# A change to a kernel

A Trainium2 kernel in Tile. Each change is traced through the code before it is run; then its result is given, and at the end why.

## The inputs

From the reference program:

~~~python
D_MODEL = 1024
BATCH = 1
SEQ = 512
DEPTH = 2
PLE_DIM = 256
EPS = 1e-6
MLA_HEADS = 4
MLA_Q_RANK = 384
MLA_KV_RANK = 256
MLA_NOPE = 128
MLA_ROPE = 64
MLA_V = 128
MLA_WIDTH = MLA_HEADS * MLA_V
ROPE_THETA = 10000.0
Q_BLOCK = 128
GLA_HEADS = 4
GLA_DK = 64
GLA_DV = 128
GLA_WIDTH = GLA_HEADS * GLA_DV
GLA_GATE_RANK = 16
GLA_TAU = 16.0
GLA_CHUNK = 64
D_MIX = MLA_WIDTH + GLA_WIDTH
IN_SPLITS = (
    MLA_Q_RANK,
    MLA_KV_RANK,
    MLA_ROPE,
    MLA_WIDTH,
    GLA_HEADS * GLA_DK,
    GLA_HEADS * GLA_DK,
    GLA_WIDTH,
    GLA_GATE_RANK,
    GLA_GATE_RANK,
    GLA_WIDTH,
)
D_IN = sum(IN_SPLITS)
HEAD_DIM = 64
N_ATTN_HEADS = 8
ATTN_WIDTH = N_ATTN_HEADS * HEAD_DIM
DILATED_PATTERNS = ((128, 1), (512, 4), (2048, 16))
NEG_INF = -1e30
N_DELTA_HEADS = 4
DELTA_DK = 128
DELTA_DV = 128
DELTA_K_WIDTH = N_DELTA_HEADS * DELTA_DK
DELTA_V_WIDTH = N_DELTA_HEADS * DELTA_DV
DELTA_CONV = 4
DELTA_CHUNK = 64
MIX_WIDTH = ATTN_WIDTH + DELTA_V_WIDTH
D_FF = 2816
def setup_inputs(seed=0):
    out = dict(first_inputs(seed))
    for name, value in second_inputs(seed + 1).items():
        if name != "x":
            out[name + "_2"] = value
    return out
def setup_inputs(seed=0):
    import zlib
    import numpy as np
    out = dict(_drawn_inputs(seed))
    spreads = {}
    factors = {'mla_q_norm': 8.0, 'mla_kv_norm': 8.0, 'ple_norm': 5.507, 'ffn_conv_b_2': 4.492}
    for name, (base, spread) in spreads.items():
        noise = np.random.default_rng([zlib.crc32(name.encode()), seed]).standard_normal(out[name].shape)
        drawn = base * np.exp(spread * noise) if base else spread * noise
        out[name] = __import__('jax').numpy.asarray(drawn.astype(out[name].dtype))
    for name, factor in factors.items():
        out[name] = (out[name] * factor).astype(out[name].dtype)
    return out
~~~

## The kernel

This version passes the check below. Parts that the changes do not touch are left out, as marked.

~~~python
from contextlib import ExitStack
import numpy as np
import concourse.bass as bass
import concourse.tile as tile
from concourse import mybir
F32 = mybir.dt.float32
F32R = mybir.dt.float32r
I32 = mybir.dt.int32
AF = mybir.ActivationFunctionType
ALU = mybir.AluOpType
AX = mybir.AxisListType
PSUM = bass.MemoryType.PSUM
DRAM = bass.MemoryType.DRAM
P = 128
SEQ = 512
NT = SEQ // P
D = 1024
KT = D // P
EPS = 1e-6
LAYERS = 2
# ... lines 21 to 23 left out
WR, WH, NRT = 2, 4, 4
# ... lines 25 to 32 left out
    same = (r[:, None] // 64) == (r[None, :] // 64)
    f = np.float32
    ident = np.eye(P, dtype=f)
# ... lines 36 to 46 left out
    eye16 = np.broadcast_to(np.eye(16, dtype=f), (P, 16, 16))
    ib, jb = i % 64, np.arange(64)[None, :]
    m16 = (ib // 32 == jb // 32) & (ib % 32 >= 16) & (jb % 32 < 16)
    m32 = (ib >= 32) & (jb < 32)
# ... lines 51 to 80 left out
def body(ctx, tc, a, out, plan, n1=LAYERS, n2=LAYERS, dbg=None):
# ... lines 82 to 84 left out
    def pool(name, stack, bufs=1, **kw):
        return stack.enter_context(tc.tile_pool(name=name, bufs=bufs, reuse_waits="tile", **kw))
# ... lines 87 to 91 left out
    sml = pool("sml", ctx, bufs=4)
    wk = pool("wk", ctx, bufs=2)
    dr = ctx.enter_context(tc.tile_pool(name="dr", bufs=2, space=DRAM))
    psum = ctx.enter_context(tc.tile_pool(name="psum", bufs=1, space=PSUM))
    banks, turn = {}, {}
    def deal(**roles):
        banks.clear()
        banks.update(roles)
    def bank(role):
        b = banks[role]
        i = turn[role] = (turn.get(role, -1) + 1) % len(b)
        return psum.tile([P, 512], F32, tag=f"b{b[i]}", name=f"ps_{role}")
    deal(mm=(0, 1, 2, 3), tr=(4, 5, 6, 7))
    ident = base.tile([P, P], F32, name="ident")
    powm = base.tile([P, 4], F32, name="powm")
    nc.gpsimd.memset(powm, -0.5)
    ones = base.tile([P, 4], F32, name="ones")
    nc.gpsimd.memset(ones, 1.0)
    off = [0]
    lead = [0]
    def take(n, pick):
# ... lines 113 to 115 left out
        with tc.high_priority(offset=lead[0]):
# ... lines 117 to 119 left out
            lo = wts.tile([P, 1024], F32R, tag="wl", name="wl", bufs=WH)
# ... lines 121 to 123 left out
    def take_n(name, l, cols, kts):
        c = len(cols)
        g = max(1, 1024 // c)
        res = []
        for i in range(0, len(kts), g):
            ks = kts[i:i + g]
            def pick(I, ks=ks):
                w = I[name][l][:, cols]
                return np.concatenate([w[k * P:(k + 1) * P] for k in ks], 1)
            hi, lo = take(c * len(ks), pick)
            for j in range(len(ks)):
                res.append((hi[:, j * c:(j + 1) * c], lo[:, j * c:(j + 1) * c]))
        return res
    def take_t(name, l, colsets, kt):
# ... lines 138 to 141 left out
        hi, lo = take(P * kt * len(colsets), pick)
        res = []
        for i in range(len(colsets)):
            res.append([(hi[:, (i * kt + k) * P:(i * kt + k + 1) * P],
                         lo[:, (i * kt + k) * P:(i * kt + k + 1) * P]) for k in range(kt)])
        return res
    def mm3(ps, l, r, start, stop):
        nc.tensor.matmul(ps, l[0], r[0], start=start, stop=False)
        nc.tensor.matmul(ps, l[0], r[1], start=False, stop=False)
        nc.tensor.matmul(ps, l[1], r[0], start=False, stop=stop)
    def cut(pair, sl):
        return pair[0][:, sl], pair[1][:, sl]
    def tsl(t, n=P):
        return slice(t * n, (t + 1) * n)
    def v4(ap):
        return ap.rearrange("p (t c) -> p t c", t=NT)
    def mid(ap, n):
        return ap.unsqueeze(1).to_broadcast([ap.shape[0], n, ap.shape[1]])
    def end(ap, n):
        return ap.unsqueeze(2).to_broadcast([P, ap.shape[1], n])
    late = []
    def flush():
# ... lines 164 to 169 stand in the diff
            pss = [bank("mm") for _ in range(NT)]
            for k in range(nk):
                for t in range(NT):
                    mm3(pss[t][:, :c], cut(xk[k], tsl(t)), w[k], k == 0, k == nk - 1)
            for t in range(NT):
                evac(t, pss[t])
            return
        for t in range(NT):
# ... lines 178 to 183 stand in the diff
            if t in then:
                then[t]()
    def t_out(w, xk, evac):
        nk = len(w)
# ... lines 188 to 193 stand in the diff
        pss = []
        banks["first"] = (0, 1, 2, 4)
        for t in range(NT):
            ps = bank("first")
            for k in range(KT):
                mm3(ps[:, :c], cut(xk[k], tsl(t)), w[k], k == 0, k == KT - 1)
            if late:
                late.pop(0)()
            if t in then:
                then[t]()
            pss.append(ps)
        return pss
    def t_out_halves(ws, xk):
        pss = [bank("mm") for _ in ws]
        for hf in range(2):
            sl = slice(hf * 256, hf * 256 + 256)
            for w, ps in zip(ws, pss):
                for k in range(len(w)):
                    mm3(ps[:, sl], w[k], cut(xk[k], sl), k == 0, k == len(w) - 1)
                flush()
        return pss
    def split(src, hi, lo):
        nc.scalar.copy(hi, src)
        nc.vector.tensor_tensor(lo, src, hi.bitcast(F32), ALU.subtract)
    def split_scaled(src, s, hi, lo):
        nc.scalar.activation(hi, src, AF.Copy, scale=s)
        nc.vector.scalar_tensor_tensor(lo, src, s, hi.bitcast(F32), ALU.mult, ALU.subtract)
    def flip(src, n=NT, role="tr", w=P):
        ps = bank(role)
        for j in range(n):
            nc.tensor.transpose(ps[:w, tsl(j)], src[:, tsl(j, w)], ident)
        return ps
    def rstd(ss, w, inv_n, pl=sml, bufs=4):
        r = pl.tile([P, 4], F32, tag="rstd", name="rstd", bufs=bufs)
        nc.gpsimd.tensor_scalar(r[:, :w], ss, inv_n, EPS, ALU.mult, ALU.add)
        r2 = sml.tile([P, 4], F32, tag="rstd2", name="rstd2")
        nc.gpsimd.tensor_tensor(r2[:, :w], r[:, :w], powm[:, :w], ALU.pow)
        return r2
    def sumsq(src, junk):
        ss = sml.tile([P, 1], F32, tag="ss", name="ss")
        nc.scalar.activation(junk, src, AF.Square, accum_out=ss)
        return ss
    H0, H1 = slice(0, 512), slice(512, 1024)
    def rstd2(halves, junk):
        ss = sml.tile([P, 2], F32, tag="ss2", name="ss2")
# ... lines 239 to 242 left out
        r2 = sml.tile([P, 1], F32, tag="r2o", name="r2o")
# ... lines 244 to 254 left out
    def act_tiles():
        xh = [acts.tile([P, 4, SEQ], F32R, tag="xh", name="xh", bufs=2) for _ in range(2)]
        xl = [acts.tile([P, 4, SEQ], F32R, tag="xl", name="xl", bufs=2) for _ in range(2)]
        return xh, xl
# ... lines 259 to 262 left out
    def klist(xt):
        xh, xl = xt
        return [(xh[k // 4][:, k % 4], xl[k // 4][:, k % 4]) for k in range(KT)]
    def norm_t(halves, gain, t, xt, pl=wk, bufs=2, r=None):
# ... lines 267 to 278 left out
    def tmp(n=512):
        return wk.tile([P, 512], F32, tag="th", name="th")[:, :n]
# ... lines 281 to 284 left out
        sv = src.rearrange("p h (s d) -> p h s d", s=2)
# ... lines 286 to 290 left out
        nc.scalar.activation(th, src, AF.Tanh, scale=0.5)
        nc.vector.scalar_tensor_tensor(dst, th, 1.0, src, ALU.add, ALU.mult)
    def heads(ap, h=4):
        return ap.rearrange("p (h d) -> p h d", h=h)
# ... lines 295 to 362 left out
    def layer1(l, xt, xd, CS, SN, cst, pss):
        scan, diag2, icst1, amask = cst
        lead[0] = 15
        xk = klist(xt)
# ... lines 367 to 374 left out
            def gt(tag, n):
                return pc.tile([P, SEQ], F32, tag=tag, name=tag, bufs=n)
# ... lines 377 to 468 left out
                S = pc.tile([P, 8, P], F32, tag="S", name="S", bufs=1)
# ... lines 470 to 483 left out
                    nc.tensor.matmul(o[:, tsl(t)], gs[h]["A"][:, t], gv[:, t, tsl(h)], start=t == 0, stop=False)
# ... lines 485 to 492 left out
                ss = sml.tile([P, 4], F32, tag="ss4", name="ss4")
# ... lines 494 to 627 left out
                    mx = sml.tile([P, 1], F32, tag="mx", name="mx")
                    nc.vector.tensor_reduce(mx, s, AX.X, ALU.max, negate=True)
                    e = pa.tile([P, 512], F32, tag="e", name="e", bufs=EB)
                    ls = sml.tile([P, 1], F32, tag="ls", name="ls")
# ... lines 632 to 646 left out
            def values(h, hf, pp):
                sl = slice(hf * 256, hf * 256 + 256)
                o = bank("o")[:, :256]
                for j in range(NT):
                    mm3(o, (vm[0][:, j, tsl(h)], vm[1][:, j, tsl(h)]), (pp[0][:, j], pp[1][:, j]), j == 0, j == NT - 1)
                y = pa.tile([P, 256], F32, tag="y", name="y", bufs=2)
                nc.vector.tensor_tensor(y, o, sga[:, h, sl], ALU.mult)
                split(y, yt[0][0][:, h, sl], yt[1][0][:, h, sl])
# ... lines 655 to 666 left out
        with ExitStack() as co:
# ... lines 668 to 673 left out
            for c in range(2):
                w = take_n("w_out", l, np.arange(c * 512, c * 512 + 512), range(KT))
                def ev(t, ps, c=c):
                    xs = x[:, t, c * 512:c * 512 + 512]
                    nc.vector.tensor_tensor(xs, ps, xs, ALU.add)
                    if c == 1:
                        with tc.high_priority(offset=0):
                            norm_t(two(x[:, t]), g, t, x2)
# ... lines 682 to 688 left out
            last = l == LAYERS - 1
# ... lines 690 to 693 left out
            for c in range(2):
                w = take_n("w_ple_gate", l, np.arange(c * 512, c * 512 + 512), range(KT))
                def ev(t, ps, c=c):
# ... lines 697 to 720 left out
    def block2(xt, xd, pss):
        with ExitStack() as c2:
# ... lines 723 to 727 left out
            for l in range(LAYERS):
                p_ = b2.tile([P, PAR2], F32, name=f"par2_{l}")
                nc.sync.dma_start(p_, a["par2"][l])
                par.append(p_)
                r_ = b2.tile([P, ROW2], F32, name=f"row2_{l}")
                nc.sync.dma_start(r_, a["row2"][l:l + 1, :].partition_broadcast(P))
                row.append(r_)
            dA = [dr.tile([P, 4, 256], F32, name=f"dA{l}", bufs=1) for l in range(LAYERS)]
            dT = [[dr.tile([P, 4, 256], F32, name=f"dT{l}{i}", bufs=1) for i in range(2)] for l in range(LAYERS)]
            zt = tmp()
            nc.gpsimd.memset(zt, 0.0)
            for l in range(n2):
                for d in dT[l]:
                    for g in range(2):
                        nc.sync.dma_start(d[:, 2 * g:2 * g + 2], zt.rearrange("p (h c) -> p h c", h=2))
            for l in range(n2):
                yk, mix0 = mix2(l, rt, xt, par[l], row[l], dA[l], dT[l], pss)
                xt, xd, pss = ffn2(l, rt, xd, par[l], yk, mix0)
        return xd
    def mix2(l, rt, xt, par, row, dA, dT, pss):
        lead[0] = 50
        xk = klist(xt)
# ... lines 750 to 756 stand in the diff
            def cc(n):
                return cst2[:, CST2[n][0]:CST2[n][0] + CST2[n][1]]
# ... lines 759 to 765 stand in the diff
                return ap.rearrange("p h t -> p (h t)")
            F, B = slice(0, 64), slice(64, 128)
            HF = (F, B)
            def b64(ap):
                return ap.rearrange("p (n c) -> p n c", c=64)
            d_gain, a_log, dt_b = row[:, 0:128], row[:, 128:132], row[:, 132:136]
            half_w = pm.tile([P, 48], F32, name="half_w")
            nc.vector.tensor_scalar(half_w, par[:, 0:48], 0.5, None, ALU.mult)
            banks["mm"] = (0, 1, 2, 4, 5, 6, 7)
            z = [rt() for _ in range(NT)]
            bb, aa = s16("bb"), s16("aa")
            for j in range(2):
                def ev(t, ps, j=j):
                    zs, th = z[t][:, tsl(j, 256)], tmp(256)
                    hs = slice(2 * j, 2 * j + 2)
                    silu2(ps[:, :256], th if j else zs, 256)
                    if j == 0:
                        nc.vector.scalar_tensor_tensor(heads(zs, 2), heads(zs, 2), 0.5, mid(d_gain, 2), ALU.mult, ALU.mult)
                        nc.vector.tensor_copy(bb[:, hs, t], ps[:, 256:258])
                        nc.vector.tensor_copy(aa[:, hs, t], ps[:, 258:260])
                        return
                    for i in range(2):
# ... lines 788 to 791 left out
                        nc.vector.tensor_copy(aa[o, hs, t], ps[i, 258:260])
                if j == 0:
                    for t in range(NT):
                        ev(t, pss[t])
                else:
                    n_out(z_w(l, j), xk, 260, ev)
            banks["mm"] = (0, 1, 2)
            beta, sp, e1, graw = s16("beta"), s16("sp"), s16("e1"), s16("graw")
            nc.scalar.activation(beta, bb, AF.Tanh, scale=0.5)
            nc.vector.tensor_scalar(beta, beta, 0.5, 0.5, ALU.mult, ALU.add)
            nc.vector.tensor_tensor(aa, aa, end(dt_b, NT), ALU.add)
            nc.scalar.activation(e1, aa, AF.Abs)
            nc.scalar.activation(e1, e1, AF.Exp, scale=-1.0)
            nc.scalar.activation(e1, e1, AF.Ln, bias=1.0)
            nc.vector.tensor_scalar(sp, aa, 0.0, None, ALU.max)
            nc.vector.tensor_tensor(sp, sp, e1, ALU.add)
            ea = pm.tile([P, 4], F32, name="ea")
            nc.scalar.activation(ea, a_log, AF.Exp)
            nc.vector.tensor_scalar(ea, ea, -1.0, None, ALU.mult)
            nc.vector.tensor_tensor(graw, sp, end(ea, NT), ALU.mult)
# ... lines 812 to 832 stand in the diff
            def chunks(ap):
                return ap.rearrange("p (t u c) -> p t u c", t=NT, u=2)
            def conv_silu_(m, ps, dst):
                acc = gt("cv", 5)
                nc.scalar.activation(acc, ps, AF.Copy, scale=half_w[:, 4 * m + 3:4 * m + 4])
                for j in range(1, 4):
                    nc.vector.scalar_tensor_tensor(acc[:, j:], ps[:, :SEQ - j], half_w[:, 4 * m + 3 - j:4 * m + 4 - j],
                                                   acc[:, j:], ALU.mult, ALU.add)
                th = tmp()
                nc.scalar.activation(th, acc, AF.Tanh)
                if m % 4 < 2:
                    nc.vector.scalar_tensor_tensor(dst, th, 1.0, acc, ALU.add, ALU.mult)
                else:
                    for u in range(2):
                        nc.vector.scalar_tensor_tensor(chunks(dst)[:, :, 1 - u], chunks(th)[:, :, u], 1.0,
                                                       chunks(acc)[:, :, u], ALU.add, ALU.mult)
            def dn(m, dst):
                w, = take_t("w_in_2", l, [o_[3] + np.arange(m * P, m * P + P)], KT)
                t_out(w, xk, lambda ps: conv_silu(m, ps, dst))
            low = {"A": 0, "qT": 0, "ET": 1, "kN": 1}
            def set4(tag, dt_=F32):
                if tag in low:
                    return op_tile(low[tag], tag, dt_)
                return pm.tile([P, 4, SEQ], dt_, tag=tag, name=tag, bufs=1)
            def rows(ap):
                return [ap[:, i] for i in range(4)]
# ... lines 859 to 866 stand in the diff
            def k_rows(h):
                nc.scalar.copy(kN[h], flip(kT[h]))
                sq = tmp()
                for t in range(NT):
                    nc.scalar.activation(sq[:, tsl(t)], kN[h][:, tsl(t)], AF.Square, accum_out=ssk[:, h, t:t + 1])
                rk = rstd(ssk[:, h], 4, 1.0)
# ... lines 873 to 883 stand in the diff
                    for p in HF:
# ... lines 885 to 930 stand in the diff
                        nc.tensor.matmul(ps[p, tsl(t, 64)], chunks(kT[h])[:, t, u], chunks(qT[h])[:, t, u],
                                         start=True, stop=True)
                for u, p in enumerate(HF):
                    nc.vector.tensor_tensor(chunks(ET_[p, h])[:, :, u], b64(ps[p]), b64(E[p, h // 2, tsl(h % 2, 256)]),
                                            ALU.mult)
# ... lines 936 to 1004 stand in the diff
                        for t in range(NT):
                            for p, b in zip(HF, ps):
# ... lines 1007 to 1013 stand in the diff
                        for j in range(2):
                            nc.scalar.activation(chunks(wT_[:, 2 * g + j])[:, :, u], b64(ps[:, tsl(j, 256)]), AF.Copy,
# ... lines 1016 to 1123 stand in the diff
                    mm3(ps, cut(klist(yt)[k], tsl(t)), wo[k], k == 0, k == KT - 1)
                nc.scalar.copy(mix0[t], ps)
            units = []
# ... lines 1127 to 1156 stand in the diff
            dbg(f"y2{l}", yt[0][0].bitcast(F32), [P, 4, SEQ])
            dbg(f"y2d{l}", yt[0][1].bitcast(F32), [P, 4, SEQ])
        return klist(yt), mix0
    PART = (14, 8)
    def ffn2(l, rt, xd, par, yk, mix0):
        with ExitStack() as cf:
            pf = pool(f"pf{l}", cf)
            deal(mm=(0, 1, 2, 3), tr=(4, 5, 6, 7))
            lead[0] = 80
# ... lines 1166 to 1171 left out
            def add_norm(t, m, g, src, dst):
                xs = pf.tile([P, D], F32, tag="xs", name="xs", bufs=2)
                nc.sync.dma_start(xs, src[:, t])
                r = rstd2(m, [tmp(), tmp()])
# ... lines 1176 to 1180 left out
            def ev(t, ps):
                m = [mix0[t], half()]
                nc.scalar.copy(m[1], ps)
                with tc.high_priority(offset=80):
                    add_norm(t, m, g1, xd, xm)
                    norm_t(m, g2, t, x2)
            n_out(take_n("w_out_2", l, np.arange(512, 1024), range(KT)), yk, 512, ev)
            xk = klist(x2)
            lead[0] = 5
            w0, b0 = 48, 48 + 132
            def conv(m, ps):
                acc = rt()
                nc.scalar.activation(acc, ps, AF.Identity, scale=par[:, w0 + 3 * m + 2:w0 + 3 * m + 3],
                                     bias=par[:, b0 + m:b0 + m + 1])
# ... lines 1195 to 1201 left out
            last = l == n2 - 1
            x3 = xo = pss = None
            for part, npair in enumerate(PART):
                hid = klist(act_tiles()) if part == 0 else []
                while len(hid) < npair:
                    hid.append((pf.tile([P, SEQ], F32R, tag="hh", name="hh", bufs=8),
# ... lines 1208 to 1230 left out
                for c in range(2):
                    w = take_n("ffn_w_out_2", l, np.arange(c * 512, c * 512 + 512), range(done, done + npair))
                    def ev(t, ps, c=c, part=part):
                        if part == 0:
                            nc.scalar.copy(fp[t][c], ps)
                            return
                        nc.vector.tensor_tensor(fp[t][c], fp[t][c], ps, ALU.add)
                        if c == 1:
                            with tc.high_priority(offset=40):
                                add_norm(t, fp[t], g3, xm, out if last else xo)
                                if not last:
                                    norm_t(fp[t], g4, t, x3)
# ... lines 1243 to 1296 left out
~~~

## The check

Each version is built for the chip and then run in the instruction-level simulator with its race detector on. The run must end, and the outputs must be finite and agree with the reference within bounds. A version can fail by a data race, a semaphore race, a deadlock, NaN or inf, wrong values, a read of memory that it has not written, or a refusal by the build. The simulator fills memory that was never written with NaN and refuses most reads of bytes that still belong to an earlier tile. Tile gives a tile its slot at its first write; tiles of one tag take their slots in the order in which the code first writes them, while other ready work may be reordered; a deadlock over slots is found when the kernel is built. The race detector takes semaphore waits and drains, with what follows from them, as order. Queue order serves between TensorE's matmuls and transposes, except in the row-tile case below; on another engine it does not order a compute instruction's write after an earlier compute instruction's read, whatever the distance. It also counts as data races, when nothing orders them, two engines on one PSUM bank and 32-partition quadrant, reads included; two matmuls from different row tiles of one tiling mode into one bank and quadrant; and two Pool instructions in which different Q7 cores both read or both write the same 16 partitions, the cores being counted from each operand's start partition. A wait on an engine's compute instruction covers its earlier compute instructions. Most reads of SBUF or PSUM bytes last written under another tensor's name are refused, padding included.

## Change 1, to the kernel above

~~~diff
--- before.py
+++ after.py
@@ -164,6 +164,21 @@
         with tc.high_priority(offset=0):
             while late:
                 late.pop(0)()
+    steps = []
+    def later(n, fn):
+        steps.append([n, fn])
+    def tick():
+        for s in steps:
+            s[0] -= 1
+        while True:
+            due = [s for s in steps if s[0] <= 0]
+            if not due:
+                return
+            steps.remove(due[0])
+            due[0][1]()
+    def settle():
+        while steps:
+            tick()
     def n_out(w, xk, c, evac, k_outer=False, then={}):
         nk = len(w)
         if k_outer:
@@ -178,6 +193,7 @@
             ps = bank("mm")
             for k in range(nk):
                 mm3(ps[:, :c], cut(xk[k], tsl(t)), w[k], k == 0, k == nk - 1)
+                tick()
             if late:
                 late.pop(0)()
             evac(t, ps)
@@ -188,6 +204,7 @@
         ps = bank("mm")
         for k in range(nk):
             mm3(ps, w[k], xk[k], k == 0, k == nk - 1)
+            tick()
         flush()
         evac(ps)
     def first(w, xk, c, then={}):
@@ -750,7 +767,8 @@
         rng, o_ = rng2, o2
         with ExitStack() as cm:
             pm = pool(f"pm{l}", cm)
-            deal(mm=(0, 1, 2), tr=(3,), d=(4, 5, 6, 7), pv=(4,), qv=(5,), dS=(6, 7), po=(5,),
+            cm.enter_context(tc.manual_schedule(engines={mybir.EngineType.PE}))
+            deal(mm=(0, 1, 2), tr=(3,), d=(4, 5, 6, 7), pv=(4,), qv=(5,), dS=(6, 7), po=(3,),
                  s=(0, 1, 4), pt=(2, 5), o=(3,), mo=(6, 7))
             cst2 = pm.tile([P, CONSTS["cst2"].shape[1]], F32, name="cst2")
             nc.sync.dma_start(cst2, a["cst2"])
@@ -759,7 +777,7 @@
             def gt(tag, n):
                 return pm.tile([P, SEQ], F32, tag=tag, name=tag, bufs=n)
             def dt():
-                return gt("dt", 6)
+                return gt("dt", 8)
             def s16(nm):
                 return pm.tile([P, 4, NT], F32, name=nm)
             def f16(ap):
@@ -812,21 +830,23 @@
             ngraw = s16("ngraw")
             nc.vector.tensor_scalar(ngraw, graw, -1.0, None, ALU.mult)
             decl = pm.tile([P, 4, NT, 2], F32, name="decl")
-            ps = bank("d")
-            nc.tensor.matmul(ps[:, 0:16], cc("tri"), f16(graw), start=True, stop=True)
-            nc.tensor.matmul(ps[:, 16:32], cc("same"), f16(graw), start=True, stop=True)
-            pd = ps[:, 32:64].rearrange("p (h t u) -> p h t u", h=4, u=2)
-            for u in range(2):
-                for g in range(2):
-                    hs = slice(2 * g, 2 * g + 2)
-                    nc.tensor.matmul(pd[:, hs, :, u ^ g], cc("same")[:, 64 * u:64 * u + 1].to_broadcast([P, P]),
-                                     graw[:, hs], start=True, stop=True)
             kd, eg = s16("kd"), s16("eg")
-            nc.vector.tensor_copy(f16(eg), ps[:, 0:16])
-            nc.vector.tensor_tensor(f16(kd), ps[:, 16:32], f16(eg), ALU.subtract)
-            nc.scalar.activation(kd, kd, AF.Exp)
-            nc.scalar.activation(eg, eg, AF.Exp)
-            nc.scalar.activation(decl, pd, AF.Exp)
+            def decays():
+                ps = bank("d")
+                nc.tensor.matmul(ps[:, 0:16], cc("tri"), f16(graw), start=True, stop=True)
+                nc.tensor.matmul(ps[:, 16:32], cc("same"), f16(graw), start=True, stop=True)
+                pd = ps[:, 32:64].rearrange("p (h t u) -> p h t u", h=4, u=2)
+                for u in range(2):
+                    for g in range(2):
+                        hs = slice(2 * g, 2 * g + 2)
+                        nc.tensor.matmul(pd[:, hs, :, u ^ g], cc("same")[:, 64 * u:64 * u + 1].to_broadcast([P, P]),
+                                         graw[:, hs], start=True, stop=True)
+                nc.vector.tensor_copy(f16(eg), ps[:, 0:16])
+                nc.vector.tensor_tensor(f16(kd), ps[:, 16:32], f16(eg), ALU.subtract)
+                nc.scalar.activation(kd, kd, AF.Exp)
+                nc.scalar.activation(eg, eg, AF.Exp)
+                nc.scalar.activation(decl, pd, AF.Exp)
+            later(6, decays)
             def conv_silu(m, ps, dst):
                 with tc.high_priority(offset=0):
                     conv_silu_(m, ps, dst)
@@ -859,8 +879,8 @@
             wT_, ET_, kN, qT = set4("A"), set4("ET"), rows(set4("kN")), rows(set4("qT"))
             nc.gpsimd.memset(ET_, 0.0)
             kT = rows(set4("kT"))
-            A = pm.tile([P, 2, SEQ], F32, name="A")
-            E = pm.tile([P, 2, SEQ], F32, name="E")
+            EA = set4("lo")
+            E, A = EA[:, 0:2], EA[:, 2:4]
             ssk, ssq = s16("ssk"), s16("ssq")
             sv, sa, sk = s16("sv"), s16("sa"), s16("sk")
             cq, cq2 = s16("cq"), s16("cq2")
@@ -873,11 +893,16 @@
                 nc.vector.tensor_tensor(sv[:, h], beta[:, h], rk[:, :4], ALU.mult)
                 nc.vector.tensor_tensor(sa[:, h], sv[:, h], rk[:, :4], ALU.mult)
                 nc.vector.tensor_tensor(sk[:, h], sa[:, h], eg[:, h], ALU.mult)
-            for h in range(4):
-                dn(4 + h, kT[h])
-                late.append(lambda h=h: k_rows(h))
+            def k_heads():
+                for h in range(4):
+                    dn(4 + h, kT[h])
+                    later(10, lambda h=h: k_rows(h))
+                    if h % 2:
+                        later(2 if h == 1 else 1, lambda g=h // 2: log_decays(g))
+                        later(11, lambda g=h // 2: k_scores(g))
             tri = cc("tri")
-            for g in range(2):
+            dk = [None, None]
+            def log_decays(g):
                 M = bank("d")
                 for i in range(8):
                     h, t, o = 2 * g + i // NT, i % NT, M[:, tsl(i, 64)]
@@ -885,46 +910,47 @@
                         nc.tensor.matmul(o[p], ngraw[:, h, t:t + 1].to_broadcast([P, 64]), tri[:, p], start=True, stop=False)
                     for p in HF:
                         nc.tensor.matmul(o[p], tri[:, p], graw[:, h, t:t + 1].to_broadcast([P, 64]), start=False, stop=True)
-                d = dt()
+                dk[g] = d = dt()
                 nc.vector.tensor_tensor(b64(d), b64(M), mid(cc("mask_ls"), 8), ALU.add)
                 nc.vector.scalar_tensor_tensor(b64(E[:, g]), b64(M), -1.0, mid(cc("mask_u"), 8), ALU.mult, ALU.add)
-                flush()
                 nc.scalar.activation(d, d, AF.Exp)
                 nc.scalar.activation(E[:, g], E[:, g], AF.Exp)
-                G = bank("d")
+            def k_scores(g):
+                G, d = bank("d"), dk[g]
                 for i in range(8):
                     for p in HF:
                         kc = chunks(kT[2 * g + i // NT])[:, i % NT, HF.index(p)]
                         nc.tensor.matmul(G[p, tsl(i, 64)], kc, kc, start=True, stop=True)
                 nc.vector.tensor_tensor(d, d, G, ALU.mult)
                 nc.vector.tensor_tensor(b64(A[:, g]), b64(d), end(f16(sa[:, 2 * g:2 * g + 2]), 64), ALU.mult)
-                nc.scalar.dma_start(dA[:, 2 * g:2 * g + 2], A[:, g].rearrange("p (h c) -> p h c", h=2))
+                nc.sync.dma_start(dA[:, 2 * g:2 * g + 2], A[:, g].rearrange("p (h c) -> p h c", h=2))
+                if g:
+                    invert()
             def diag(d, u):
                 row_ = 4 * 256
                 return bass.AP(d.tensor, d.offset + 16 * (u * row_ + u % 4), [[64, 16], [row_, 16], [1, 16]])
-            LR = dt().rearrange("p (b r c) -> p b r c", b=2, r=16)
-            Lb, Rb = LR[:, 0], LR[:, 1]
-            for u in range(8):
-                nc.scalar.dma_start(Lb[16 * u:16 * u + 16], diag(dA, u))
-            nc.sync.dma_start(Rb, a["eye16"])
-            tmpb = tmp(256).rearrange("p (r c) -> p r c", r=16)
-            for j in range(15):
-                n = 15 - j
-                tv = tmpb[:, :n, :j + 1]
-                nc.vector.tensor_tensor(tv, Lb[:, j + 1:, j:j + 1].to_broadcast([P, n, j + 1]),
-                                        Rb[:, j:j + 1, :j + 1].to_broadcast([P, n, j + 1]), ALU.mult)
-                nc.vector.tensor_tensor(Rb[:, j + 1:, :j + 1], Rb[:, j + 1:, :j + 1], tv, ALU.subtract)
-            nc.vector.tensor_copy(Lb, Rb.rearrange("p r c -> p c r"))
-            for u in range(8):
-                nc.scalar.dma_start(diag(dT[0], u), Rb[16 * u:16 * u + 16])
-                nc.scalar.dma_start(diag(dT[1], u), Lb[16 * u:16 * u + 16])
+            def invert():
+                LR = dt().rearrange("p (b r c) -> p b r c", b=2, r=16)
+                Lb, Rb = LR[:, 0], LR[:, 1]
+                for u in range(8):
+                    nc.sync.dma_start(Lb[16 * u:16 * u + 16], diag(dA, u))
+                nc.sync.dma_start(Rb, a["eye16"])
+                tmpb = tmp(256).rearrange("p (r c) -> p r c", r=16)
+                for j in range(15):
+                    n = 15 - j
+                    tv = tmpb[:, :n, :j + 1]
+                    nc.vector.tensor_tensor(tv, Lb[:, j + 1:, j:j + 1].to_broadcast([P, n, j + 1]),
+                                            Rb[:, j:j + 1, :j + 1].to_broadcast([P, n, j + 1]), ALU.mult)
+                    nc.vector.tensor_tensor(Rb[:, j + 1:, :j + 1], Rb[:, j + 1:, :j + 1], tv, ALU.subtract)
+                nc.vector.tensor_copy(Lb, Rb.rearrange("p r c -> p c r"))
+                for d, b in zip(dT, (Rb, Lb)):
+                    for u in range(8):
+                        nc.sync.dma_start(diag(d, u), b[16 * u:16 * u + 16])
+                merge_start()
             def q_rows(h):
-                sq = tmp()
-                nc.scalar.activation(sq, qT[h], AF.Square)
-                ps = bank("tr")
+                sq, ps = tmp(), flip(qT[h])
                 for t in range(NT):
-                    nc.tensor.matmul(ps[:, t:t + 1], sq[:, tsl(t)], ones[:, 0:1], start=True, stop=True)
-                nc.vector.tensor_copy(ssq[:, h], ps[:, 0:NT])
+                    nc.scalar.activation(sq[:, tsl(t)], ps[:, tsl(t)], AF.Square, accum_out=ssq[:, h, t:t + 1])
                 ps = bank("tr")[:, :256]
                 for t in range(NT):
                     for u, p in enumerate(HF):
@@ -936,69 +962,68 @@
                 rq = rstd(ssq[:, h], 4, 1.0)
                 nc.vector.tensor_scalar(cq[:, h], rq[:, :4], float(P ** -0.5), None, ALU.mult)
                 nc.vector.tensor_tensor(cq2[:, h], cq[:, h], cq[:, h], ALU.mult)
-            for h in range(4):
-                dn(h, qT[h])
-                late.append(lambda h=h: q_rows(h))
             vs = rows(set4("vs"))
-            for h in range(4):
-                vT = gt("cv", 5)
-                dn(8 + h, vT)
-                late.append(lambda h=h, vT=vT: nc.vector.tensor_tensor(v4(vs[h]), v4(flip(vT)), end(sv[:, h], P), ALU.mult))
-            lead[0] = 30
             aqT = pm.tile([P, 4, SEQ], F32, name="aqT")
             akT = pm.tile([P, 4, SEQ], F32, name="akT")
             av = pm.tile([P, NT, SEQ], F32, name="av")
             cs2 = gt("cs", 1)
             nc.sync.dma_start(cs2, a["rope"])
             cos, sin = v4(cs2[:, 0:256]), v4(cs2[:, 256:512])
-            for i, dst, s in ((0, aqT, 0.125), (1, akT, 1.0)):
-                def ev(t, ps, dst=dst, s=s):
+            w_v = []
+            def ev_a(dst, s):
+                def ev(t, ps):
                     r = gt("cv", 5)
                     rope(heads(ps, 8), cos[:, t], sin[:, t], heads(r, 8))
-                    nc.scalar.activation(dst[:, :, tsl(t)], v4(flip(r)), AF.Copy, scale=s)
-                n_out(take_n("w_in_2", l, rng(i), range(KT)), xk, 512, ev)
-            w_v = take_n("w_in_2", l, rng(2), range(KT))
+                    def turned():
+                        nc.scalar.activation(dst[:, :, tsl(t)], v4(flip(r)), AF.Copy, scale=s)
+                        if dst is akT and t == NT - 1:
+                            operands()
+                    later(7, turned)
+                return ev
             def v_rows(t, role="mm"):
                 ps = bank(role)
                 for k in range(KT):
                     mm3(ps, cut(xk[k], tsl(t)), w_v[k], k == 0, k == KT - 1)
-                flush()
+                    tick()
                 nc.scalar.copy(av[:, t], ps)
-            for t in range(2):
-                v_rows(t)
-            yt = act_tiles()
             def halves(f):
                 ps = bank("d"), bank("d")
                 for i in range(8):
                     for p, b in zip(HF, ps):
                         f(i, p, b)
                 return tuple(zip(HF, ps))
-            def merges():
-                uN = pm.tile([P, NT, SEQ], F32, tag="kT", name="uN", bufs=1)
+            uN = []
+            def merge_start():
+                uN.append(pm.tile([P, NT, SEQ], F32, tag="kT", name="uN", bufs=1))
                 for g in range(2):
-                    T, TT = dt(), dt()
-                    for x, d in ((T, dT[0]), (TT, dT[1])):
-                        nc.scalar.dma_start(x.rearrange("p (h c) -> p h c", h=2), d[:, 2 * g:2 * g + 2])
-                    As = dt(), dt()
-                    for A_, m in zip(As, ("m16", "m32")):
-                        nc.gpsimd.tensor_tensor(b64(A_), b64(A[:, g]), mid(cc(m), 8), ALU.mult)
-                    for A_ in As:
-                        if A_ is As[1]:
-                            for j in range(2):
-                                ps = bank("d")
-                                for t in range(NT):
-                                    nc.tensor.transpose(ps[F, tsl(t)], TT[:, tsl(NT * j + t, 64)], ident)
-                                for u, p in enumerate(HF):
-                                    nc.scalar.copy(b64(T[p, tsl(j, 256)]), chunks(ps[F])[:, :, u])
-                        X = dt()
-                        for p, ps in halves(lambda i, p, b: nc.tensor.matmul(
-                                b[p, tsl(i, 64)], A_[p, tsl(i, 64)], TT[p, tsl(i, 64)], start=True, stop=True)):
-                            nc.scalar.copy(X[p], ps[p])
-                        for p, ps in halves(lambda i, p, b: nc.tensor.matmul(
-                                b[p, tsl(i, 64)], T[p, tsl(i, 64)], X[p, tsl(i, 64)], start=True, stop=True)):
-                            nc.vector.tensor_tensor(TT[p], TT[p], ps[p], ALU.subtract)
-                    Tk = dt()
+                    merge(g, 46 + 2 * g)
+            def merge(g, wait):
+                T, TT = dt(), dt()
+                for x, d in ((T, dT[0]), (TT, dT[1])):
+                    nc.sync.dma_start(x.rearrange("p (h c) -> p h c", h=2), d[:, 2 * g:2 * g + 2])
+                X, Tk = dt(), dt()
+                As = Tk, A[:, g]
+                for A_, m in zip(As, ("m16", "m32")):
+                    nc.gpsimd.tensor_tensor(b64(A_), b64(A[:, g]), mid(cc(m), 8), ALU.mult)
+                def left(A_):
+                    for p, ps in halves(lambda i, p, b: nc.tensor.matmul(
+                            b[p, tsl(i, 64)], A_[p, tsl(i, 64)], TT[p, tsl(i, 64)], start=True, stop=True)):
+                        nc.scalar.copy(X[p], ps[p])
+                def right():
+                    for p, ps in halves(lambda i, p, b: nc.tensor.matmul(
+                            b[p, tsl(i, 64)], T[p, tsl(i, 64)], X[p, tsl(i, 64)], start=True, stop=True)):
+                        nc.vector.tensor_tensor(TT[p], TT[p], ps[p], ALU.subtract)
+                def turn():
+                    for j in range(2):
+                        ps = bank("d")
+                        for t in range(NT):
+                            nc.tensor.transpose(ps[F, tsl(t)], TT[:, tsl(NT * j + t, 64)], ident)
+                        for u, p in enumerate(HF):
+                            nc.scalar.copy(b64(T[p, tsl(j, 256)]), chunks(ps[F])[:, :, u])
+                def last():
+                    right()
                     nc.vector.tensor_tensor(b64(Tk), b64(TT), end(f16(sk[:, 2 * g:2 * g + 2]), 64), ALU.mult)
+                def values_():
                     for j in range(2):
                         h = 2 * g + j
                         ps = bank("d"), bank("d")
@@ -1007,7 +1032,8 @@
                                 nc.tensor.matmul(b[p, tsl(t)], TT[p, tsl(NT * j + t, 64)], vs[h][p, tsl(t)],
                                                  start=True, stop=True)
                         for p, b in zip(HF, ps):
-                            nc.scalar.copy(uN[p, :, tsl(h)], v4(b[p]))
+                            nc.scalar.copy(uN[0][p, :, tsl(h)], v4(b[p]))
+                def keys():
                     for u, (p, ps) in enumerate(halves(lambda i, p, b: nc.tensor.matmul(
                             b[:, tsl(i, 64)], kN[2 * g + i // NT][p, tsl(i % NT)], Tk[p, tsl(i, 64)],
                             start=True, stop=True))):
@@ -1016,108 +1042,147 @@
                                                  scale=-1.0)
                     for h in (2 * g, 2 * g + 1):
                         nc.vector.tensor_tensor(v4(kN[h]), v4(kN[h]), end(kd[:, h], P), ALU.mult)
-                S = pm.tile([P, 4, P], F32, tag="S", name="S", bufs=3)
-                nc.gpsimd.memset(S, 0.0)
-                order = [(g, 2 * g + j) for j in range(2) for g in range(2)]
-                for t in range(NT):
-                    vn = gt("vn", 2)
-                    qv = bank("qv")
-                    for u in range(2):
-                        pv = bank("pv")
-                        for x, ps in ((wT_, pv), (None, qv)):
-                            for g, h in order:
-                                xh = qT[h] if x is None else x[:, h]
-                                nc.tensor.matmul(ps[HF[u ^ g], tsl(h)], chunks(xh)[:, t, u ^ g], S[:, h],
-                                                 start=True, stop=True)
-                            if x is not None:
-                                for g in range(2):
-                                    p, c = HF[u ^ g], tsl(g, 256)
-                                    nc.vector.tensor_tensor(vn[p, c], uN[p, t, c], pv[p, c], ALU.add)
-                        if 2 * t + u < 7:
-                            S_ = pm.tile([P, 4, P], F32, tag="S", name="S", bufs=3)
-                            nc.gpsimd.tensor_tensor(S_, S, end(decl[:, :, t, u], P), ALU.mult)
-                            dS = bank("dS"), bank("dS")
-                            for g, h in order:
-                                p = HF[u ^ g]
-                                nc.tensor.matmul(dS[g][:, tsl(h % 2)], kN[h][p, tsl(t)], vn[p, tsl(h)], start=True, stop=True)
-                            for g in range(2):
-                                Sg = S_[:, 2 * g:2 * g + 2]
-                                nc.vector.tensor_tensor(Sg, Sg, heads(dS[g][:, :256], 2), ALU.add)
-                            S = S_
-                    oN = uN[:, t]
-                    nc.vector.tensor_tensor(v4(oN), v4(qv), end(eg[:, :, t], P), ALU.mult)
-                    po = bank("po")
-                    for h in range(4):
-                        nc.tensor.matmul(po[:, tsl(h)], ET_[:, h, tsl(t)], vn[:, tsl(h)], start=True, stop=True)
-                    nc.vector.tensor_tensor(oN, oN, po, ALU.add)
-                    sq = dt()
-                    nc.scalar.activation(sq, oN, AF.Square)
-                    ss = sml.tile([P, 4], F32, tag="ss4", name="ss4")
-                    nc.vector.tensor_reduce(ss, v4(sq), AX.X, ALU.add)
-                    nc.vector.tensor_tensor(ss, ss, cq2[:, :, t], ALU.mult)
-                    r = rstd(ss, 4, 1.0 / P)
-                    r2 = sml.tile([P, 4], F32, tag="r2", name="r2")
-                    nc.vector.tensor_tensor(r2, r[:, :4], cq[:, :, t], ALU.mult)
-                    nc.vector.tensor_tensor(v4(oN), v4(oN), end(r2, P), ALU.mult)
-                    nc.vector.tensor_tensor(oN, oN, z[t], ALU.mult)
-                return uN
-            with tc.high_priority(offset=600):
-                oN = merges()
-            qe, qo = set4("A", F32R), set4("qT", F32R)
-            ke, ko, kl = set4("kN", F32R), set4("ET", F32R), set4("vs", F32R)
-            for own, oth, qx, kx in ((F, B, qe, ke), (B, F, qo, ko)):
-                nc.scalar.copy(kx[own], akT[own])
-                nc.sync.dma_start(kx[oth].bitcast(F32), kx[own].bitcast(F32))
-                nc.vector.tensor_tensor(kl[own], akT[own], kx[own].bitcast(F32), ALU.subtract)
-                nc.scalar.copy(qx[own], aqT[own])
-                nc.vector.tensor_tensor(qx[oth], aqT[own], qx[own].bitcast(F32), ALU.subtract)
+                    if g:
+                        later(3, scan_start)
+                for i, fn in enumerate((lambda: left(As[0]), right, turn, lambda: left(As[1]), last, values_, keys)):
+                    later(wait + 4 * i, fn)
+            order = [(g, 2 * g + j) for j in range(2) for g in range(2)]
+            Ss, vns, qvs = [], [], []
+            def state():
+                Ss.append(pm.tile([P, 4, P], F32, tag="S", name="S", bufs=3))
+                return Ss[-1]
+            def scan_start():
+                nc.gpsimd.memset(state(), 0.0)
+                chunk(0)
+            def chunk(n):
+                t, u = n // 2, n % 2
+                if u == 0:
+                    vns.append(gt("vn", 3))
+                    qvs.append(bank("qv"))
+                vn, qv, pv, S = vns[t], qvs[t], bank("pv"), Ss[n]
+                for g, h in order:
+                    nc.tensor.matmul(pv[HF[u ^ g], tsl(h)], chunks(wT_[:, h])[:, t, u ^ g], S[:, h], start=True, stop=True)
+                for g in range(2):
+                    p, c = HF[u ^ g], tsl(g, 256)
+                    nc.vector.tensor_tensor(vn[p, c], uN[0][p, t, c], pv[p, c], ALU.add)
+                for g, h in order:
+                    nc.tensor.matmul(qv[HF[u ^ g], tsl(h)], chunks(qT[h])[:, t, u ^ g], S[:, h], start=True, stop=True)
+                if n < 7:
+                    nc.gpsimd.tensor_tensor(state(), S, end(decl[:, :, t, u], P), ALU.mult)
+                    later(2, lambda: update(n))
+                else:
+                    later(4, lambda: delta_norm(NT - 1))
+                if u:
+                    nc.vector.tensor_tensor(v4(uN[0][:, t]), v4(qv), end(eg[:, :, t], P), ALU.mult)
+            def update(n):
+                t, u = n // 2, n % 2
+                vn, S_ = vns[t], Ss[n + 1]
+                dS = bank("dS"), bank("dS")
+                for g, h in order:
+                    p = HF[u ^ g]
+                    nc.tensor.matmul(dS[g][:, tsl(h % 2)], kN[h][p, tsl(t)], vn[p, tsl(h)], start=True, stop=True)
+                for g in range(2):
+                    Sg = S_[:, 2 * g:2 * g + 2]
+                    nc.vector.tensor_tensor(Sg, Sg, heads(dS[g][:, :256], 2), ALU.add)
+                if u == 0 and t:
+                    delta_norm(t - 1)
+                later(3, lambda: chunk(n + 1))
+            def delta_norm(t):
+                oN = uN[0][:, t]
+                po = bank("po")
+                for h in range(4):
+                    nc.tensor.matmul(po[:, tsl(h)], ET_[:, h, tsl(t)], vns[t][:, tsl(h)], start=True, stop=True)
+                nc.vector.tensor_tensor(oN, oN, po, ALU.add)
+                sq = dt()
+                nc.scalar.activation(sq, oN, AF.Square)
+                ss = sml.tile([P, 4], F32, tag="ss4", name="ss4")
+                nc.vector.tensor_reduce(ss, v4(sq), AX.X, ALU.add)
+                nc.vector.tensor_tensor(ss, ss, cq2[:, :, t], ALU.mult)
+                r = rstd(ss, 4, 1.0 / P)
+                r2 = sml.tile([P, 4], F32, tag="r2", name="r2")
+                nc.vector.tensor_tensor(r2, r[:, :4], cq[:, :, t], ALU.mult)
+                nc.vector.tensor_tensor(v4(oN), v4(oN), end(r2, P), ALU.mult)
+                nc.vector.tensor_tensor(oN, oN, z[t], ALU.mult)
+                if t == NT - 1:
+                    operands()
             def delta_out(t):
-                ps = flip(oN[:, t], role="po")
+                ps = flip(uN[0][:, t], role="po")
                 yh, yl = yt[0][1][:, :, tsl(t)], yt[1][1][:, :, tsl(t)]
                 split(v4(ps)[:, 0:2], yh[:, 0:2], yl[:, 0:2])
                 for i, o in (HF, HF[::-1]):
                     split(v4(ps)[:, 2:4, i], yh[:, 2:4, o], yl[:, 2:4, o])
+            qs, ks = [], []
+            ready = []
+            def operands():
+                ready.append(1)
+                if len(ready) < 2:
+                    return
+                qs.extend([set4("A", F32R), set4("qT", F32R)])
+                ks.extend([(set4("kN", F32R), set4("vs", F32R)), (set4("ET", F32R), set4("lo", F32R))])
+                for own, oth, qx, (kx, lx) in ((F, B, qs[0], ks[0]), (B, F, qs[1], ks[1])):
+                    nc.scalar.copy(kx[own], akT[own])
+                    nc.sync.dma_start(kx[oth].bitcast(F32), kx[own].bitcast(F32))
+                    nc.vector.tensor_tensor(lx[own], akT[own], kx[own].bitcast(F32), ALU.subtract)
+                    nc.sync.dma_start(lx[oth].bitcast(F32), lx[own].bitcast(F32))
+                    nc.scalar.copy(qx[own], aqT[own])
+                    nc.vector.tensor_tensor(qx[oth], aqT[own], qx[own].bitcast(F32), ALU.subtract)
+            yt = []
+            k_heads()
+            for h in range(4):
+                dn(h, qT[h])
+                later(10, lambda h=h: q_rows(h))
+            for h in range(4):
+                vT = gt("cv", 5)
+                dn(8 + h, vT)
+                later(10, lambda h=h, vT=vT: nc.vector.tensor_tensor(v4(vs[h]), v4(flip(vT)), end(sv[:, h], P), ALU.mult))
+            lead[0] = 30
+            n_out(take_n("w_in_2", l, rng(0), range(KT)), xk, 512, ev_a(aqT, 0.125))
+            n_out(take_n("w_in_2", l, rng(1), range(KT)), xk, 512, ev_a(akT, 1.0))
+            w_v.extend(take_n("w_in_2", l, rng(2), range(KT)))
+            for t in range(NT):
+                v_rows(t)
+            settle()
+            yt.extend(act_tiles())
             lead[0] = 5
             lnc = gt("cs", 1)
             nc.sync.dma_start(lnc, a["lnc"])
             wo = []
             mix0 = [rt() for _ in range(NT)]
-            def scores(qt, hs, ls):
+            def scores(qt, hs):
                 with tc.high_priority(offset=0):
-                    return scores_(qt, hs, ls)
-            def scores_(qt, hs, ls):
+                    return scores_(qt, hs)
+            def scores_(qt, hs):
                 n = (qt + 1) * P
                 w = max(n, 256)
                 s = bank("s")
-                e = gt("dt", 6)
+                e = gt("dt", 8)
                 for i, h in enumerate(hs):
-                    own = (F, B)[h % 2]
-                    qx, kx = ((qe, ke), (qo, ko))[h % 2]
-                    q_, o_s = qx[:, h // 2, tsl(qt)], s[:, i * w:(i + 1) * w]
+                    kx, lx = ks[h % 2]
+                    q_, o_s = qs[h % 2][:, h // 2, tsl(qt)], s[:, i * w:(i + 1) * w]
                     nc.tensor.matmul(o_s, q_, kx[:, h // 2, :w], start=True, stop=False)
-                    nc.tensor.matmul(o_s, q_[own], kl[own, h // 2, :w], start=False, stop=True)
+                    nc.tensor.matmul(o_s, q_, lx[:, h // 2, :w], start=False, stop=True)
                     mx = sml.tile([P, 1], F32, tag="mx2", name="mx2", bufs=6)
+                    sm = sml.tile([P, 1], F32, tag="sm2", name="sm2", bufs=6)
                     eh = e[:, i * n:(i + 1) * n]
                     nc.vector.tensor_tensor_reduce(out=eh, in0=s[:, i * w:i * w + n], in1=lnc[:, SEQ - n:], op0=ALU.add,
                                                    op1=ALU.min, scale=-1.0, scalar=3e38, accum_out=mx)
-                    nc.scalar.activation(eh, eh, AF.Exp, scale=-1.0, bias=mx, accum_out=ls[:, h:h + 1])
+                    nc.scalar.activation(eh, eh, AF.Exp, scale=-1.0, bias=mx, accum_out=sm)
+                    nc.vector.reciprocal(sm, sm)
+                    nc.vector.tensor_scalar(eh, eh, sm, None, ALU.mult)
                 return e
             def weigh(qt, hs, e):
                 n = (qt + 1) * P * len(hs)
                 p_ = gt("cv", 5)
                 nc.scalar.copy(p_[:, :n], flip(e, n // P, role="pt")[:, :n])
                 return p_
-            def values(qt, hs, p_, o):
-                for i, h in enumerate(hs):
-                    for j in range(qt + 1):
-                        nc.tensor.matmul(o[:, tsl(h, 64)], p_[:, tsl(i * (qt + 1) + j)], av[:, j, tsl(h, 64)],
+            def values(qt, pair, o):
+                c = qt + 1
+                for j in range(c):
+                    for h, p_, i in pair:
+                        nc.tensor.matmul(o[tsl(h % 2, 64), tsl(h // 2)], av[:, j, tsl(h, 64)], p_[:, tsl(i * c + j)],
                                          start=j == 0, stop=j == qt)
-            def finish(qt, ls, o):
-                nc.vector.reciprocal(ls, ls)
-                y = gt("y", 2)
-                nc.vector.tensor_tensor(heads(y, 8), heads(o, 8), end(ls, 64), ALU.mult)
-                ps = flip(y, role="pt")
-                split(v4(ps), yt[0][0][:, :, tsl(qt)], yt[1][0][:, :, tsl(qt)])
+            def finish(qt, o):
+                split(v4(o), yt[0][0][:, :, tsl(qt)], yt[1][0][:, :, tsl(qt)])
             def project(t):
                 ps = bank("mo")
                 for k in range(KT):
@@ -1127,30 +1192,30 @@
             for qt in range(NT):
                 g = 2 if qt < 2 else 1
                 units += [(qt, tuple(range(h, h + g)), h + g == 8) for h in range(0, 8, g)]
-            st, per = {}, {}
-            D1, D2, IW = 2, 5, 9
-            IV = [2 + 2 * i for i in range(NT - 2)]
-            IO = range(6, 6 + 4)
+            st, per, pend = {}, {}, []
+            D1, D2, IW = 3, 5, 0
+            IO = range(2, 2 + NT)
             for i in range(len(units) + D2):
                 if i < len(units):
                     qt, hs, _ = units[i]
-                    if qt not in per:
-                        per[qt] = (sml.tile([P, 8], F32, tag="ls8", name="ls8", bufs=2), bank("o"))
-                    st[i] = scores(qt, hs, per[qt][0])
+                    st[i] = scores(qt, hs)
                 if 0 <= i - D1 < len(units):
                     qt, hs, _ = units[i - D1]
                     st[i - D1] = weigh(qt, hs, st[i - D1])
-                if i in IV:
-                    v_rows(2 + IV.index(i), "mo")
                 if i == IW:
                     wo.extend(take_n("w_out_2", l, np.arange(512), range(KT)))
                 if i in IO:
                     delta_out(IO.index(i))
                 if i - D2 >= 0:
                     qt, hs, end_ = units[i - D2]
-                    values(qt, hs, st[i - D2], per[qt][1])
+                    pend.extend((h, st[i - D2], j) for j, h in enumerate(hs))
+                    if len(pend) == 2:
+                        if qt not in per:
+                            per[qt] = bank("o")
+                        values(qt, pend, per[qt])
+                        pend.clear()
                     if end_:
-                        finish(qt, *per[qt])
+                        finish(qt, per[qt])
                         if qt:
                             project(qt - 1)
             project(NT - 1)
~~~

### Trace

1. The hunks in order.
- `steps`, `later`, `tick` and `settle` form a countdown queue at trace time. `tick()` is added per k in `n_out` and `t_out`.
- `mix2` gains `tc.manual_schedule` for PE, and role `po` moves from bank 5 to bank 3. `dt` goes from 6 to 8 buffers.
- `decays` becomes a deferred function.
- `E` and `A` become halves of one tile, tag `lo`. is followed by the deferral of `log_decays`, `k_scores` and `invert`, and their DMAs move to `nc.sync`.
- `q_rows` takes squares from a transpose.
- The merge is cut into seven steps, with `X` reused, `Tk` as scratch and `A` masked in place. The scan becomes `chunk`/`update`/`delta_norm`, `vn` 3.
- `operands` adds a full-height low part of k. Attention normalises `e` directly and writes its output transposed. `y` and `ls8` go, `sm2` comes.

2. Trip counts, with T as ticks since `later(6, decays)`. `dn(4)` gives T 1..8, so `decays` runs at 6. `k_rows(0)` is queued at 8 and runs at 18. After `dn(5)`, at T=16, `k_rows(1)` is set for 26, `log_decays(0)` for 18 and `k_scores(0)` for 27. After `dn(6)`, `k_rows(2)` is set for 34. After `dn(7)`, at T=32, `k_rows(3)` is set for 42, `log_decays(1)` for 33 and `k_scores(1)` for 43. `sk` reads `eg`, written at 6. `k_scores(0)` reads `sa[:, 0:2]`, written at 18 and 26, and `k_scores(1)` reads values from 34 and 42. Each read follows its write.

3. q and v. The q heads end at 40, 48, 56 and 64, so `q_rows` runs at 50, 58, 66 and 74. E was written at 18 and 33. The v heads end at 72, 80, 88 and 96, so `vs` is written at 82, 90, 98 and 106.

4. Merge. `invert` and `merge_start` run at T=43. Group 0 runs at 89, 93, 97, 101, 105, 109 and 113, group 1 two ticks later each. Does `values_` read `vs` before it exists? Group 0 at 109 reads heads 0 and 1 (82, 90). Group 1 at 111 reads heads 2 and 3 (98, 106). The margin is five ticks, but it holds.

5. `uN` has tag `kT`, one buffer, and is first written at 109. A reader of old `kT` emitted after that could close a cycle. The last is `q_rows(3)` at 74.

6. Merge arithmetic. `As = Tk, A[:, g]`: the m16 product goes to Tk before A is masked in place, and the DMA from A to `dA` was traced earlier. Tk is read by the first `left` and overwritten only in `last`. X is rewritten after `right` has read it. `turn` refreshes T from the updated TT, as the removed loop did.

7. `dt` slots. The two groups hold T, TT, Tk and X each: 2 × 4 = 8. `dk` and `LR` have their last readers traced before X is first written at 89. `sq = dt()` in `delta_norm` comes at 130 or later, when the merges are over. With 8 buffers no slot waits on a later instruction; with 6 it would have.

8. Scan. Group 1's `keys` at 115 sets `scan_start` for 118. `chunk(0)` is at 118, `update(0)` at 120, `chunk(1)` at 123, and `chunk(7)` at 118+35=153, with `delta_norm(3)` at 157. `delta_norm(0..2)` come in updates 2, 4 and 6 (130, 140, 150), each after both chunks of that t. `vn`: `vns[t+1]` is written while `vns[t]` waits, so two of three live. `Ss[n+1]` is appended in `chunk(n)` before `update(n)` reads it. In `chunk`, `vn` reads `uN[:, t]` in both halves before the u=1 line overwrites it.

9. Banks with PE in program order. `qv` (bank 5) stays open from chunk 2t to 2t+1; in between come only pv (4), dS (6, 7), po and tr (3), and mm (0, 1, 2). The last `d` use is at 115. Bank 3 serves both `tr` and `po`: each use writes and traces its readers within one function, `delta_norm` and `turned` included. The ticks inside an open mm group touch banks 3 to 7 only, so they clear none of its bits.

10. Row tiles. `halves` and `values_` give F and B their own banks. `update` sends g=0 to `dS[0]` and g=1 to `dS[1]`, one row half each. The score matmul that used half the rows is now full height. No bank tile gets two row tiles.

11. Operands. `turned` for aqT runs at 111, 119, 127 and 135. For akT it runs at 143, 151, 159 and 167. `operands` is reached at 157 (returns) and at 167 (acts), inside `v_rows(0)`. The old A, qT, kN, ET, vs and lo readers all end by 157. The body of `op_tile` is left out; its tags are the ones used before.

12. Scores. `qx` holds q high in own rows and q low in the other. `lx` holds k low in both, the other half by DMA. The full product adds low times low, which is closer to exact. Every row of `lx` is written before use.

13. q norm. `flip(qT[h])` puts tokens on partitions, swapped halves included, and the free sum over 128 equals the removed product with ones. All four columns of `ssq[:, h]` are written.

14. Attention output. The out operand is partitions 64·(h%2), columns `tsl(h//2)`, with stationary `av` [128 keys, 64] and moving `p_` [128 keys, 128 queries]. In a pair, j interleaves two open groups in one bank, both starting at j=0. The Trainium skill's PSUM page says that a starting matmul clears the bank only over the quadrants it writes. Head even writes quadrants 0 and 1, head odd 2 and 3, so neither clears the other. The next pair starts after the previous is complete. `v4(o)` then has channel (h%2)·64+d in block h//2, the layout the removed flip gave.

15. Attention pipeline. `delta_out` runs at i=2..5 in bank 3, and `per[0]` is taken at i=5 after `delta_out(3)`. `finish(0)` is at i=8, `per[1]` at 9. For single-head units, `p_` of i-6 to i-3 live: four of five. `e` lives four of eight. `wo` is loaded at i=0, and `project(0)` comes at i=12. `sm` is summed by ScalarE, inverted and applied within one unit, with six buffers.

16. Other slots. `cv` holds at most two v tiles, one accumulator and one rope tile. `lnc` takes `cs` after `settle`, past every rope read. `yt` is written after the last `v_rows`, so xt is free. Space: E and A 8 KiB against `lo` 8, `dt` +4, `vn` +2, `y` −4: about +2 KiB, total not formable.

17. DMAs. `dA`, `dT` and `diag` access the same ranges as before, now on sync. Their order rests on Tile's tracked dependencies, not on the queue.

18. Forecast: the version should pass. The riskiest new access is `values_` reading `vs` under hand-counted ticks, closed by `later(10, ...)` at 106 against 111. What remains open is space and unseen builder behaviour around the manual PE order.

Verdict before the run: it passes the check (chance of passing: 80 in 100).

### Result

The version passed the check. It also gave the right result on a Trainium2 chip.

## Why change 1 passed

A near version read memory that it had not written, or went out of bounds:

~~~text
RuntimeError: Attempt to read data for sbuf tensor akT_6757 (id: 987) accessed memory that's potentially conflicting with
  - pj1_5836 (line 702, 
~~~

From that version to this one:

~~~diff
--- before.py
+++ after.py
@@ -975,5 +975,9 @@
                     r = gt("cv", 5)
                     rope(heads(ps, 8), cos[:, t], sin[:, t], heads(r, 8))
-                    later(7, lambda: nc.scalar.activation(dst[:, :, tsl(t)], v4(flip(r)), AF.Copy, scale=s))
+                    def turned():
+                        nc.scalar.activation(dst[:, :, tsl(t)], v4(flip(r)), AF.Copy, scale=s)
+                        if dst is akT and t == NT - 1:
+                            operands()
+                    later(7, turned)
                 return ev
             def v_rows(t, role="mm"):
@@ -1109,5 +1113,9 @@
                     split(v4(ps)[:, 2:4, i], yh[:, 2:4, o], yl[:, 2:4, o])
             qs, ks = [], []
+            ready = []
             def operands():
+                ready.append(1)
+                if len(ready) < 2:
+                    return
                 qs.extend([set4("A", F32R), set4("qT", F32R)])
                 ks.extend([(set4("kN", F32R), set4("vs", F32R)), (set4("ET", F32R), set4("lo", F32R))])
~~~

The place that could most easily have broken is `operands()`, which copies all of `akT` and `aqT` into the score operands. By the countdowns it is first reached at tick 157, from `delta_norm(3)`. The four `akT` writes in `turned` run at ticks 143, 151, 159 and 167, so at 157 tiles 2 and 3 are unwritten. Here the call at 157 only appends to `ready` and returns at `if len(ready) < 2`. The second call follows the write of tile 3 at 167, under `if dst is akT and t == NT - 1`, and does the copies. By then `aqT` is complete (135) and the scan's readers of the reused tags are traced.

The near version lacks both tests, so its copies were traced at 157. Its message names a read of `akT_6757` in bytes that conflict with `pj1_5836`. The message as shown does not print the reading instruction; in the printed code `akT` is read only in `operands()`, first by `nc.scalar.copy(kx[own], akT[own])`.

The deciding rule comes from the stated check and the message: for most reads, a tile's bytes must be written under its own name before the read. Tile orders accesses as the code traces them and cannot order a read after a write traced later.

The trace in hindsight. Step 11 decided it: it puts `operands` at 157, where it returns, and at 167, where it acts, and the recount agrees. It gives the last `akT` write at 167 but does not say outright that the copies need it. Step 18 ranked `values_` reading `vs` (106 against 111) as the riskiest access; the near run shows that the `akT` read was the one that had failed. Step 11 left the body of `op_tile` open, and steps 16 and 18 left the space total and the builder's handling of the manual PE order open. The pass settles these for this build, and the chip run gave the right result.

To carry over. When work is deferred by a hand-counted tick queue, compute the tick of every producer of each tile that a deferred consumer reads. Where two chains feed one consumer, check that it runs only after the later of them.
